# A change to a kernel

A Trainium2 kernel in raw Bass. Each change is traced through the code before it is run; then its result is given, and at the end why.

## The inputs

From the reference program:

~~~python
D_MODEL = 1024
BATCH = 1
SEQ = 512
DEPTH = 2
MLA_HEADS = 8
MLA_Q_LORA = 256
MLA_KV_LORA = 128
MLA_NOPE = 64
MLA_ROPE = 32
MLA_V = 64
MLA_WIDTH = MLA_HEADS * MLA_V
DIFF_HEADS = 4
DIFF_HEAD_DIM = 64
DIFF_WIDTH = DIFF_HEADS * 2 * DIFF_HEAD_DIM
DIFF_ROT = DIFF_HEAD_DIM // 4
ROPE_THETA = 500000.0
Q_BLOCK = 128
DEEPNORM_ALPHA = (2 * DEPTH) ** 0.25
DEEPNORM_BETA = (8 * DEPTH) ** -0.25
LN_EPS = 1e-5
RMS_EPS = 1e-6
IN_SPLITS = (MLA_Q_LORA, MLA_KV_LORA, MLA_ROPE, MLA_WIDTH,
             DIFF_WIDTH, DIFF_WIDTH, DIFF_WIDTH, DIFF_WIDTH, 2 * D_MODEL)
IN_COLS = sum(IN_SPLITS)
SSM_WIDTH = 512
SSM_GROUP = 16
SSM_GROUPS = SSM_WIDTH // SSM_GROUP
SSM_STATE = 64
LOG_DT_MIN = math.log(1e-3)
LOG_DT_MAX = math.log(1e-1)
ATTN_HEADS = 8
HEAD_DIM = 64
ATTN_WIDTH = ATTN_HEADS * HEAD_DIM
D_FF = 2816
FFN_RES = 0.5
N_SUB = 3
IN_WIDTH = SSM_WIDTH + 3 * ATTN_WIDTH + ATTN_HEADS + 2 * D_MODEL
_drawn_inputs = setup_inputs
def setup_inputs(seed=0):
    out = dict(first_inputs(seed))
    for name, value in second_inputs(seed + 1).items():
        if name != "x":
            out[name + "_2"] = value
    return out
def setup_inputs(seed=0):
    import zlib
    import numpy as np
    out = dict(_drawn_inputs(seed))
    spreads = {}
    factors = {'g_q': 8.0,
     'w_q_up': 3.417,
     'g_kv': 8.0,
     'w_kv_up': 3.075,
     'diff_lambda': 2.829,
     'g_diff': 8.0,
     'w_branch_a': 3.06,
     'b_merge': 8.0,
     'mod_b_2': 2.9,
     'norm_pre_2': 4.306,
     'norm_post_2': 5.621,
     'ssm_a_re_2': 200.0,
     'ssm_a_im_2': 65.64,
     'ssm_log_dt_2': 80.832,
     'ssm_b_re_2': 118.52,
     'ssm_b_im_2': 114.736,
     'ssm_c_re_2': 126.632,
     'ssm_c_im_2': 125.856}
    for name, (base, spread) in spreads.items():
        noise = np.random.default_rng([zlib.crc32(name.encode()), seed]).standard_normal(out[name].shape)
        drawn = base * np.exp(spread * noise) if base else spread * noise
        out[name] = __import__('jax').numpy.asarray(drawn.astype(out[name].dtype))
    for name, factor in factors.items():
        out[name] = (out[name] * factor).astype(out[name].dtype)
    return out
~~~

## The kernel

This version passes the check below. Parts that the changes do not touch are left out, as marked.

~~~python
import math
import numpy as np
import concourse.bass as bass
from concourse import mybir
from contextlib import ExitStack
F32 = mybir.dt.float32
F32R = mybir.dt.float32r
ALU = mybir.AluOpType
ACT = mybir.ActivationFunctionType
AX = mybir.AxisListType
P = 128
D = 1024
T = 512
DEPTH = 2
KT = D // P
# ... lines 16 to 35 left out
SW, SG, SN, SP_ = 512, 16, 16, 64
# ... lines 37 to 43 left out
NSUB = 3
MODC = NSUB * 3 * D
CH = 8
# ... lines 47 to 79 left out
class Ring:
    def __init__(self, raw, hi, lo):
        self.raw, self.hi, self.lo = raw, hi, lo
    def signals(self, sem):
        own = Ring(self.raw, self.hi, self.lo)
        own.load = [sem(f"w_load{s}") for s in range(RING)]
        own.hi_done, own.lo_done, own.used = sem("w_hi_done"), sem("w_lo_done"), sem("w_used")
        return own
class Signals:
    def __init__(self, nc, ctx, ring, tag):
        self.nc, self.ctx, self.tag, self.sems = nc, ctx, tag, []
        self.ring = ring.signals(self.sem)
        self.evac = [self.sem(f"evacuated{b}") for b in range(8)]
# ... lines 93 to 120 left out
def values(nc, pe, ring, b0, xh, xl, out, after=None):
# ... lines 122 to 153 left out
def first_block(nc, block, mem, consts, own, prev, after, bank, xT, xh, xl, l, w_in, g_q, w_q_up, g_kv, w_kv_up,
# ... lines 155 to 157 left out
    ring, evac, s_x, sem = own.ring, own.evac, own.x_ready, own.sem
# ... lines 159 to 177 left out
    SG = mem("SG", [P, 2 * TT, T], F32)
# ... lines 179 to 233 left out
    B_OUT = B_BB + NG1 + 1 + 4 * (KT - NG1 - 1)
    B_END = B_OUT + KT
# ... lines 236 to 268 left out
    before = [max((d for d in range(i) if slot_of[d] is not None and slot_of[d] == slot_of[i]), default=-1) for i in range(NCH)]
    load_at, at = [], 0
    for i in range(NCH):
# ... lines 272 to 276 left out
        load_at.append(min(at, B_END))
# ... lines 278 to 286 left out
    used, turn = [0] * 8, {}
    def hold(label, b):
        turn[label] = (b, used[b])
        used[b] += 1
    if prev is None:
# ... lines 292 to 335 left out
    turns = {n: [g for g in range(NGR) if turned_after[g] == n] for n in range(B_VD, B_END)}
# ... lines 337 to 362 left out
    own.used, own.end, own.spreads, own.s_spread = used, B_END, 2 + HD, s_spread
# ... lines 364 to 366 left out
    def free(pe, label):
        b, k = turn[label]
        if k:
            pe.wait_ge(evac[b], k)
        elif prev is not None:
            pe.wait_ge(prev.evac[b], prev.used[b])
        return bank[b]
    def held(label):
        return bank[turn[label][0]]
    def read(ins, label):
        return ins.then_inc(evac[turn[label][0]], 1)
    def wait_read(eng, label):
        b, k = turn[label]
        eng.wait_ge(evac[b], k + 1)
# ... lines 381 to 389 left out
    def _(sp):
# ... lines 391 to 404 left out
        def modulation(i):
# ... lines 406 to 408 left out
            elif i < 3:
                sp.wait_ge(s_cn, 3)
                sp.wait_ge(s_sums, 1)
            elif i < FIRST_CH:
                sp.wait_ge(ring.used, B_VD)
            elif slot < 7:
# ... lines 415 to 429 left out
        if prev is None:
# ... lines 431 to 434 left out
        for n in range(B_END):
            if n < RING and prev is not None:
                sp.wait_ge(prev.ring.lo_done, prev.end + n - (RING - 1))
            if n == B_QD:
                if prev is not None:
                    sp.wait_ge(prev.s_spread, prev.spreads)
# ... lines 441 to 447 left out
            if n == 2 * RING:
                if prev is not None:
                    sp.wait_ge(prev.ring.used, prev.end)
# ... lines 451 to 458 left out
        for i in range(NCH):
            if load_at[i] == B_END:
                modulation(i)
    @block.gpsimd
    def _(pool):
        if prev is None:
# ... lines 465 to 468 left out
        for n in range(B_END):
            if n < RING and prev is not None:
                pool.wait_ge(prev.ring.used, prev.end + n - (RING - 1))
            split_lo(nc, pool, ring, n, n % 4, width(n))
    @block.tensor
    def _(pe):
# ... lines 475 to 485 left out
        if prev is None:
# ... lines 487 to 702 left out
        def tile_sums(m):
            total, square = ((free(pe, x) if m == 0 else held(x)) for x in ("mean", "square"))
            deviated(pe, m)
            last = packed_sums(nc, total, xT[:, m, :], ones[:, 2, 0:32], m == 0, m == KT - 1)
# ... lines 707 to 711 left out
        for m in range(4, KT):
# ... lines 713 to 715 left out
            for k in range(KT):
                if m == 4 and k == 2:
                    nc.tensor.matmul(free(pe, "near"), ones[:, 1, :], xT[:, 0, :], start=True, stop=True).then_inc(s_stat, 1)
# ... lines 719 to 729 left out
    def _(act):
        def hi(n):
            if n < B_END:
# ... lines 733 to 735 left out
        if prev is None:
# ... lines 737 to 854 left out
        def hi_next(n):
            if after is not None:
                act.wait_ge(ring.used, B_END + n - (RING - 1))
                split_hi(nc, act, after.ring, n, 0, n, BLK)
        for m in range(KT):
# ... lines 860 to 866 left out
            nc.scalar.activation(lnq[m % 4][:, :], xT[:, m, :], ACT.Square).then_inc(s_act, 1)
        wait_read(act, "square")
        nc.scalar.activation(lstd[:, :], lvar[:, :], ACT.Sqrt, bias=eps[:, 2:3]).then_inc(s_std, 1)
        for m in range(KT):
            act.wait_ge(s_norm, m + 1)
            nc.scalar.activation(xT[:, m, :], xT[:, m, :], ACT.Identity, bias=vcol[:, V_LB + m:V_LB + m + 1]).then_inc(s_final, 1)
            if after is not None:
                act.wait_ge(s_final, m + 1)
                nc.scalar.activation(xh[:, m, :], xT[:, m, :], ACT.Copy).then_inc(s_high, 1)
# ... lines 876 to 878 left out
    def _(dve):
        step = Count(s_dve)
        V = nc.vector
        if prev is None:
            for i in range(KT):
                dve.wait_ge(s_xhi, i + 1)
                V.tensor_tensor(xl[:, i, :], held(("in", i)), xh[:, i, :].bitcast(F32), ALU.subtract).then_inc(s_x, 1)
                read(V.tensor_copy(xT[:, i, :], held(("in", i))), ("in", i))
# ... lines 887 to 894 left out
        V.tensor_reduce(lsum[:, :], lprod[:, :, :], AX.X, ALU.add).then_inc(s_lsum, 1)
# ... lines 896 to 898 left out
        def small_root(n, x, label, e):
# ... lines 900 to 904 left out
            read(V.scalar_tensor_tensor(y, held(label)[:, 0:k], e, y, ALU.add, ALU.mult), label)
            wait_read(dve, label)
            step.done(dve, V.tensor_scalar(y, y, -0.5, 1.5, ALU.mult, ALU.add))
# ... lines 908 to 910 left out
        step.done(dve, V.scalar_tensor_tensor(cs[:, :], cs[:, :], 1.0, vcol[:, V_C:V_C + KT], ALU.add, ALU.mult))
# ... lines 912 to 915 left out
        def rotate(x, label, r, cos, sin):
# ... lines 917 to 919 left out
            return V.tensor_tensor(x, x, tmp[r, :], ALU.add)
# ... lines 921 to 946 left out
        def chunk(i):
# ... lines 948 to 950 left out
            for k in range(2):
# ... lines 952 to 955 left out
                else:
                    ins = V.scalar_tensor_tensor(macc[:, :], w, cc, macc[:, :], ALU.mult, ALU.add)
# ... lines 958 to 969 left out
        def half_chunk(h):
# ... lines 971 to 977 left out
            else:
                dve.wait_ge(s_hused, h)
                ins = V.scalar_tensor_tensor(macc_c[:, :], w, cc, macc_c[:, :], ALU.mult, ALU.add)
            ins.then_inc(s_hused, 1)
        def gated(i):
            label = ("ga", i) if i < 4 else ("gb", i - 4)
            dve.wait_ge(s_th, i + 1)
            read(V.scalar_tensor_tensor(SG[:, i, :], SG[:, i, :], 1.0, held(label)[:, :], ALU.add, ALU.mult), label)
# ... lines 986 to 1017 left out
        def probs_d(j):
# ... lines 1019 to 1024 left out
            V.scalar_tensor_tensor(a[:, :], b[:, :], rinv[:, 1, 2 * j + 1:2 * j + 2], a[:, :], ALU.mult, ALU.add).then_inc(s_p, 1)
# ... lines 1026 to 1033 left out
        def taken(n):
# ... lines 1035 to 1037 left out
            if kind == "ba":
# ... lines 1039 to 1041 left out
                read(V.scalar_tensor_tensor(G1[m][:, :], G1[m][:, :], 1.0, held(label)[:, :], ALU.add, ALU.mult), label)
                wait_read(dve, label)
            if kind == "bb":
# ... lines 1045 to 1048 left out
                read(V.scalar_tensor_tensor(b[:, :], b[:, :], 1.0, held(label)[:, :], ALU.add, ALU.mult), label)
                wait_read(dve, label)
                step.done(dve, V.tensor_tensor(a[:, :], a[:, :], b[:, :], ALU.add))
# ... lines 1052 to 1090 left out
        def residual(m):
            dve.wait_ge(ring.used, B_OUT + m + 1)
            label = ("out", m)
            if m < 4:
                read(V.scalar_tensor_tensor(xT[:, m, :], xT[:, m, :], ALPHA, held(label)[:, :], ALU.mult, ALU.add), label)
            else:
                read(V.tensor_tensor(xT[:, m, :], xT[:, m, :], held(label)[:, :], ALU.add), label)
# ... lines 1098 to 1103 left out
        for m in range(4):
            residual(m)
# ... lines 1106 to 1114 left out
        for m in range(4):
            wait_read(dve, ("out", m))
            V.tensor_tensor(xT[:, m, :], xT[:, m, :], near, ALU.subtract).then_inc(s_dev, 1)
        for m in range(4, KT):
            ins = V.scalar_tensor_tensor(xT[:, m, :], xT[:, m, :], ALPHA, near, ALU.mult, ALU.subtract)
# ... lines 1120 to 1125 left out
        for m in range(4, KT):
            residual(m)
            if m == 6:
                mod_columns(NGR - 2)
            if m < 6:
                late_chunks(B_OUT + m + 1)
        mod_columns(NGR - 1)
        dve.wait_ge(s_stat, 2)
        read(V.tensor_copy(lmean[:, :], held("mean")[:, 0:P]), "mean")
        wait_read(dve, "mean")
        step.done(dve, V.tensor_tensor(lvar[:, :], lmean[:, :], lmean[:, :], ALU.mult))
        dve.wait_ge(s_stat, 3)
        read(V.tensor_tensor(lvar[:, :], held("square")[:, 0:P], lvar[:, :], ALU.subtract), "square")
        wait_read(dve, "square")
        dve.wait_ge(s_std, 2 + HD)
        step.done(dve, V.reciprocal(lstd[:, :], lstd[:, :]))
        step.done(dve, V.tensor_tensor(lnew[:, :], lstd[:, :], lstd[:, :], ALU.mult))
        step.done(dve, V.scalar_tensor_tensor(lnew[:, :], lvar[:, :], LN_EPS, lnew[:, :], ALU.add, ALU.mult))
        step.done(dve, V.tensor_scalar(lnew[:, :], lnew[:, :], -0.5, 1.5, ALU.mult, ALU.add))
        V.tensor_tensor(lstd[:, :], lstd[:, :], lnew[:, :], ALU.mult).then_inc(s_root, 1)
        dve.wait_ge(s_root, 2 + HD)
        V.scalar_tensor_tensor(lmean[:, :], lmean[:, :], -1.0, lstd[:, :], ALU.mult, ALU.mult).then_inc(s_root, 1)
        def normalise(m):
            x, g = xT[:, m, :], vcol[:, V_LG + m:V_LG + m + 1]
            ins = V.scalar_tensor_tensor(x, x, g, held("rstd")[:, :], ALU.mult, ALU.mult)
            if m == KT - 1:
                read(ins, "rstd")
                wait_read(dve, "rstd")
            else:
                step.done(dve, ins)
            if m == 0:
                dve.wait_ge(s_spread, 4 + HD)
            V.scalar_tensor_tensor(x, held("moved")[:, :], g, x, ALU.mult, ALU.add).then_inc(s_norm, 1)
        def low_next(m):
            if after is not None:
                dve.wait_ge(s_high, m + 1)
                V.tensor_tensor(xl[:, m, :], xT[:, m, :], xh[:, m, :].bitcast(F32), ALU.subtract).then_inc(after.x_ready, 1)
        dve.wait_ge(s_spread, 3 + HD)
        for m in range(KT):
            normalise(m)
            if m:
                low_next(m - 1)
        dve.wait_ge(s_norm, KT)
        low_next(KT - 1)
        read(V.memset(lnew[:, 0:1], 0.0), "moved")
LN2 = math.log(2.0)
LN2_HI = float(np.float32(0.693359375))
LN2_LO = LN2 - LN2_HI
TWO_PI = 2 * math.pi
PI2_A = 6.28125
PI2_B = 0.0019350051879882812
PI2_C = TWO_PI - PI2_A - PI2_B
ROUND = 12582912.0
PI_IN = 3.1415925
SECOND_SIGNALS = (
# ... lines 1181 to 1187 stand in the diff
    chunk_out=4, y_turned=4, gelu_square=4, gelu_arg=4, gelu_tanh=4, skip_added=4, z_split=4, f_split=1,
    f_logits=1, f_biased=1, f_exp=1, f_log=1, cum_ready=1, scores=HF * TT, maxima=HF * TT, probs=HF * TT,
    turned=HF * TT, attended=HF, o_high=HF // 2, merged=KT)
class SecondSignals(Signals):
    def __init__(self, nc, ctx, ring, tag, layer, mixer):
        Signals.__init__(self, nc, ctx, ring, tag)
# ... lines 1194 to 1200 stand in the diff
    ident, mask, ones, eps, u_dram, g_dram = consts
    ring, evac, s, since = own.ring, own.evac, own.s, own.since
    EXITS = 2 if after is None else NSUB
    E0 = 0 if prev is None else 1
    GP = NG // 2
    V_MB, V_NP, V_NQ, V_FB, NV = 0, 72, 96, 120, 121
    vrow = mem("vrow2", [P, P], F32)
    vcol = mem("vcol2", [P, P], F32)
    H2 = 32 + HF
    fb, modc, pre_s, ms, posts = carried
    post_s, post_next = (posts[i % 2] for i in (l, l + 1))
    prow = mem("prow", [P, P], F32)
    pcol = mem("pcol", [P, 3, GP], F32)
    ldt = mem("ldt", [P, 2], F32)
    Br, Bi = mem("Br", [P, GP, SG], F32), mem("Bi", [P, GP, SG], F32)
    fw = mem("fw", [P, KT, HF], F32)
    macc = [mem(f"th{i}", [P, T], F32) for i in range(2)]
    sqt = [mem(f"sqt{i}", [P, T], F32) for i in range(2)]
    acc, roots = mem("acc2", [P, T], F32), mem("rstd", [P, 4, P], F32)
    warm = mem("warm", [P, 1], F32)
    post_r, pre_r = roots[:, 0, :], roots[:, 1, :]
    ms_t = mem("ms_t", [P, P], F32, over="tables_sb", skip=8 * P)
    th = macc
    PX = macc + sqt
    dmat = mem("dmat", [P, CH, SG], F32, over="ones")
    Bbr, Bbi = mem("Bbr", [P, GP + 1, SG], F32), mem("Bbi", [P, GP + 1, SG], F32)
    ident_r, mask_r = mem("ident_r", [P, P], F32R, over="vrow2"), mem("mask_r", [P, P], F32R, over="prow")
    pick = mem("pick", [P, HF], F32R)
    mem.align()
    big = mem.at
    HH = mem("HH", [P, FT, T], F32R)
    HL = mem("HL", [P, FT, T], F32R)
    rows_out = mem("rows_out", [P, TT, D], F32, over="HH")
    y = mem("y", [P, KT, T], F32, over="xh")
    ysq = [mem(f"ysq{i}", [P, T], F32, over="xl", skip=4 * T * i) for i in range(2)]
    ycr = [mem(f"ycr{i}", [P, T], F32, over="xl", skip=4 * T * (2 + i)) for i in range(2)]
    tot = {x: mem(f"tot_{x}", [P, T], F32, over="xl", skip=4 * T * (4 + i)) for i, x in enumerate(("sq", "ysq", "ycr"))}
    mem.at = big
    QT = mem("QT2", [P, HF // 2, T], F32)
    KTr = mem("KT2", [P, HF // 2, T], F32)
    VT = mem("VT", [P, TT, SW], F32)
    Cr, Ci = mem("Cr", [P, GP, 9, SG], F32), mem("Ci", [P, GP, 9, SG], F32)
    Kn = mem("Kn", [P, CH, P], F32)
    Btr, Bti = mem("Btr", [P, GP, P], F32), mem("Bti", [P, GP, P], F32)
    Mt = mem("Mt", [P, NG, P], F32)
    us = mem("us", [P, 4, CH, NC], F32)
    PWr, PWi = mem("PWr", [P, CH, GP], F32), mem("PWi", [P, CH, GP], F32)
    places = dict(w1=0, w2=1, re=2, ex=3, co=4, s1=5, a=6, b=7, fr=8, fi=9, tx=10, dt=11, em1=11, kf=12, y=12, m2=12,
                  r=13, x=13, cm1=13, k=14, n=14, sh=14, ki=15, yr=15)
    def home(x):
        i = places[x]
        return dict(over="vcol2", skip=64 * i) if i < 8 else dict(over="ones", skip=64 * i)
# ... lines 1253 to 1285 left out
    used, turn = [0] * 8, {}
    def hold(label, b):
        turn[label] = (b, used[b])
        used[b] += 1
    def hold_loop(label, banks, times):
        turn[label] = {b: used[b] for b in banks}
        for b in banks:
            used[b] += times
    if prev is None:
# ... lines 1295 to 1306 left out
            hold((q, t), t)
    hold("f", 4)
    for t in range(4):
        hold(("v", t), t)
    NF = 2 * KT
    NFA = 10
    parts = [(f, range(a, b)) for i in range(0, NF - NFA, 3) for f, cuts in
             zip(range(NFA + i, NFA + i + 3), ((0, 3, 6, 8), (0, 3, 6, 8), (0, 4, 8))) for a, b in zip(cuts, cuts[1:])]
    hold(("g", 0), 0)
    hold(("g", 1), 1)
    for i in range(2):
        hold(("kt", i), 2 + i)
    for i in range(8):
        hold(("bt", i), 4 + i % 4)
    for i in range(2):
        hold(("xr", i), 4 + i)
        hold(("xi", i), 6 + i)
    for f in range(2, NFA):
        hold(("g", f), f % 4 if f < NFA - 2 else f - NFA + 8)
    NI = HF * TT
    NS = NI // 2
    YS = 2
    for f in range(NFA, NF):
        hold(("g", f), 7)
    for j in range(2 * YS + 16):
        hold(("t", j), 4)
    for i in range(4):
        hold(("y", i), 5)
    for i in range(4):
        hold(("yt", i), 5)
    for j in range(NI):
        hold(("s", j), j % 4)
        if j >= 2 * YS + 16:
            hold(("t", j), 4 + j % 2)
    for p in range(HF // 2):
        hold(("o", p), 6)
    for m in range(KT):
        for i, x in enumerate(("zv", "zg", "ab")):
            hold((x, m), 3 * (m % 2) + i)
    for m in range(KT):
        hold(("mo", m), m % 4)
    for label, b in (("sq1", 7), ("ysq1", 6), ("ycr1", 5), ("post1", 4), ("pre2", 7)):
        hold(label, b)
    hold_loop("in1", range(4), FT // 2)
    hold_loop("out1", range(2), KT // 2)
    if after is None:
        hold("sq2", 7)
        hold("post2", 4)
        for k, b in enumerate((0, 1, 2, 3, 5, 6, 7, 0)):
            hold(("out", k), b)
    else:
        hold("vec_next", 5)
# ... lines 1359 to 1364 stand in the diff
    def kept(f):
        return s[f"gate_out{staged[f]}"], 16 * (staged[0:f + 1].count(staged[f]))
    def place(j):
        p, q = divmod(j // 2, TT)
        return p, q, j % 2, 2 * p + j % 2
    def free(pe, label):
        b, k = turn[label]
        if k:
            pe.wait_ge(evac[b], k)
        elif prev is not None:
            pe.wait_ge(prev.evac[b], prev.bank_used[b])
        return bank[b]
    def held(label):
        return bank[turn[label][0]]
    def read(ins, label):
        return ins.then_inc(evac[turn[label][0]], 1)
    def wait_read(eng, label):
        b, k = turn[label]
        eng.wait_ge(evac[b], k + 1)
    def stage(i):
        return (s, i) if i < NSUB else (after.s, 0)
    def taken(i, m):
        if i == 1:
            b, k = turn[("mo", m)]
            return evac[b], k + 1
        return evac[m % 2], turn[f"out{i // 2}"][m % 2] + m // 2 + 1
    B_IN = (0, 44 + 32 + 16 + 32 + 8)
    B_OF = (B_IN[0] + 44, B_IN[1] + 44)
    B_U = B_OF[0] + 32
    B_K, B_Q, B_V, B_G = B_U + 4, B_U + 8, B_U + 12, B_U + 16
    B_MG = B_G + NF
    B_MO = B_MG + 2 * KT
    B_END = B_OF[1] + 32
    assert B_MO + 8 == B_IN[1]
    CUT = [0, 6, 12, 17, 22]
    def lay(ap):
        return ap[bass.ds(l, 1)].rearrange("a (k p) c -> p (a k) c", p=P)
    mix, glu, awo, mwo = lay(mix_w_in), lay(glu_w), lay(attn_w_out), lay(mix_w_out)
    fin = [ffn_w_in[bass.ds(l, 1), i].rearrange("a (k p) c -> p (a k) c", p=P) for i in range(2)]
    fout = [ffn_w_out[bass.ds(l, 1), i].rearrange("a (k p) c -> p (a k) c", p=P) for i in range(2)]
    def rows(ap, layer):
        if len(ap.shape) == 3:
            return ap[bass.ds(layer, 1)].rearrange("a i (k c) -> (a i k) c", c=P)
        return ap[bass.ds(layer, 1)].rearrange("a (k c) -> (a k) c", c=P)
    @block.sync
    def _(sp):
        def parameters():
            sp.dma_start(prow[0:GP, :].rearrange("g (h p) -> g h p", h=2), a_re[bass.ds(l, 1)].rearrange("a (h g) p -> (a g) h p", h=2)).then_inc(s["params_in"], 16)
            sp.dma_start(prow[GP:2 * GP, :].rearrange("g (h p) -> g h p", h=2), a_im[bass.ds(l, 1)].rearrange("a (h g) p -> (a g) h p", h=2)).then_inc(s["params_in"], 16)
            for dst, ap in ((Br, b_re), (Bi, b_im)):
                for h in range(2):
                    sp.dma_start(dst[h * SP_:(h + 1) * SP_, :, :], ap[bass.ds(l, 1), h * GP:(h + 1) * GP].rearrange("a g p n -> p (a g) n")).then_inc(s["params_in"], 16)
# ... lines 1417 to 1419 left out
            for a in range(4):
                own = ssm_d[bass.ds(l, 1)].rearrange("a (h q j m) -> a h q j m", h=2, q=2, j=CH)[:, a // 2, a % 2, :, :]
                sp.dma_start(dmat[32 * a:32 * a + SG, :, :], own.broadcast_to([SG, CH, SG])).then_inc(s["params_in"], 16)
        def ffn(sub):
            def hidden(i):
                for b in range(4):
                    col = i * (2 * P) + (b // 2 * P + b % 2 * FF)
                    cols = bass.ds(col, P) if not isinstance(i, int) else slice(col, col + P)
                    if sub == 0 and isinstance(i, int) and prev is not None:
                        sp.wait_ge(prev.ring.lo_done, B_END - RING + b + 1)
                    fetch(sp, ring, i * 4 + (B_IN[sub] + b), b, fin[sub][:, :, cols])
# ... lines 1431 to 1441 left out
        def gate(f):
            column(B_G + f, (M_GA, M_GB)[f % 2], KT - 1 - f // 2)
# ... lines 1444 to 1456 left out
        for m in range(4):
            column(B_U + m, M_U, m)
        for m in range(4):
            column(B_K + m, M_K, m)
        sp.wait_ge(ring.used, B_U)
# ... lines 1462 to 1472 left out
        uv = u_dram.rearrange("(g n) (s c) -> n s g c", n=SG, s=CH)
        for t in range(CH):
            sp.dma_start(U[t * SG:(t + 1) * SG, :, :], uv[:, t, :, :]).then_inc(s["u_in"], 16)
        def taps(*steps):
            for t in steps:
                for a in range(4):
                    to = Mt[t * SG:(t + 1) * SG, :, 0:(CH - t) * SG].rearrange("p (h q j) c -> p h q j c", h=2, q=2)[:, a // 2, a % 2, :, :]
                    sp.dma_start(to, Kn[32 * a:32 * a + SG, :, t * SG:P]).then_inc(s["m_in"], 16)
        for f in range(10):
            gate(f)
        sp.wait_ge(s["m_cleared"], since["m_cleared"] + 1)
        sp.wait_ge(s["skip_added"], since["skip_added"] + 4)
        for i in range(4):
            taps(2 * i, 2 * i + 1)
            gate(10 + i)
        for f in (14, 15):
            gate(f)
        for i in range(3):
            merge_block(i)
        for i in range(3, 10):
            merge_block(i)
        for f in (10, 11):
            sp.wait_ge(*kept(f))
        for m in range(2, KT):
            if m > 2:
                for i in range(2 * m + 4, 2 * m + 6):
                    if i < 2 * KT:
                        merge_block(i)
                    else:
                        column_out(i - 2 * KT)
            sp.wait_ge(s["merged"], since["merged"] + m - 1)
            for v in range(2):
                sp.dma_start(gr[m % 2 * 2 + v][:, :], g_dram[2 * (KT - 1 - m) + v]).then_inc(s[f"gate_in{m % 2}"], 16)
        for m in range(4, KT):
            column_out(m)
        ffn(1)
        if after is None:
            cuts = (0, 4, 6, 8)
            for a, b in zip(cuts, cuts[1:]):
                for k in range(a, b):
                    wait_read(sp, ("out", k))
                sp.dma_start(out[0][:, a * P:b * P].rearrange("(t p) d -> p t d", p=P), rows_out[:, :, a * P:b * P]).then_inc(s["out_written"], 16)
            sp.wait_ge(s["out_written"], 16 * (len(cuts) - 1))
    def loads(n, b):
        return n // 4 + (min(max((n - B_MG) // 4 + 1, 0), KT // 2) if b % 2 == 0 else 0)
    @block.gpsimd
    def _(pool):
        for b in range(4):
            if prev is not None:
                pool.wait_ge(prev.ring.used, B_END - RING + b + 1)
            split_lo(nc, pool, ring, b, b, BLK)
        def quads(first, end):
# ... lines 1525 to 1538 stand in the diff
            pe.wait_ge(ring.lo_done, n + 1)
            return ring.hi[b], ring.lo[b]
        def product(out, n, b, kt, x, x_lo, wait=None, off=0, k0=0, total=None, at=0):
            wh, wl = weights(n, b)
            total = total or kt
            for k in range(kt):
                if wait is not None:
                    pe.wait_ge(wait, at + k0 + k + 1)
                cc = slice(off + k * P, off + k * P + P)
                last = mm3(nc, out, wh[:, cc], wl[:, cc], x[:, k0 + k, :], x_lo[:, k0 + k, :],
                           k0 + k == 0, k0 + k == total - 1)
            return last
        def products(labels, n0, x, x_lo, at, banks=None):
            banks = banks or [free(pe, label) for label in labels]
            order = [(k, b) for k in range(KT - 2) for b in range(4)] + [(k, b) for b in range(4) for k in (KT - 2, KT - 1)]
            for k, b in order:
                if b == 0:
                    pe.wait_ge(s["h_split"], at + k + 1)
                wh, wl = weights(n0 + b, b) if k == 0 else (ring.hi[b], ring.lo[b])
                cc = slice(k * P, k * P + P)
                last = mm3(nc, banks[b], wh[:, cc], wl[:, cc], x[:, k, :], x_lo[:, k, :], k == 0, k == KT - 1)
                if k == KT - 1:
                    last.then_inc(ring.used, 1)
        def sums(out, x, start, stop):
            for g in range(TT):
                r = slice(32 * g, 32 * g + 32)
                last = nc.tensor.matmul(out[r, 0:P], ones[:, 2, 0:32], x[:, g * P:(g + 1) * P], start=start, stop=stop)
            return last
        def spread_root(n, label, r):
            out = free(pe, label)
            pe.wait_ge(s["root_ready"], n)
            for g in range(TT):
                one_row = ident[:, 32 * g:32 * g + 1].broadcast_to([P, P])
                last = nc.tensor.matmul(out[:, g * P:(g + 1) * P], one_row, r, start=True, stop=True)
            last.then_inc(s["root_spread"], 1)
        def entry_norm():
            out = free(pe, "norm0")
            for k in range(KT):
                pe.wait_ge(s["square"], k + 1)
                sums(out, sqt[k % 2], k == 0, k == KT - 1).then_inc(s["mean_ready" if k == KT - 1 else "square_taken"], 1)
            spread_root(1, "pre0", pre_r)
        def last_sums(i):
            pe.wait_ge(s["y_added"], 6 * i + 6)
            for label, x in ([("ysq", ysq), ("ycr", ycr), ("sq", sqt)] if i < EXITS else [("sq", sqt)]):
                sums(free(pe, f"{label}{i}"), tot[label], True, False)
            for label, x in ([("ysq", ysq), ("ycr", ycr), ("sq", sqt)] if i < EXITS else [("sq", sqt)]):
                if label == "sq":
                    pe.wait_ge(*taken(i, KT - 1))
                else:
                    pe.wait_ge(s["y_square" if label == "ysq" else "y_cross"], 8 * i + KT)
                last = sums(held(f"{label}{i}"), x[(KT - 1) % 2], False, True)
            last.then_inc(s["mean_ready"], 1)
        def exit_norm(i):
            last_sums(i)
            spread_root(2 * i + 2 - E0, f"post{i}", post_r)
            if i < EXITS:
# ... lines 1595 to 1598 left out
        if prev is None:
            turn_vectors("vec", s)
        def ffn(sub):
            if sub == 0 and prev is None:
                entry_norm()
            def hidden(i):
                for b in range(4):
                    pe.wait_ge(evac[b], i + turn[f"in{sub}"][b])
                    n = i * 4 + (B_IN[sub] + b)
                    product(bank[b], n, b, KT, xh, xl).then_inc(ring.used, 1)
            for b in range(4):
                if turn[f"in{sub}"][b]:
                    pe.wait_ge(evac[b], turn[f"in{sub}"][b])
                elif prev is not None:
                    pe.wait_ge(prev.evac[b], prev.bank_used[b])
            products(None, B_IN[sub], xh, xl, 16 * sub, bank[0:4])
            with nc.tensor.Fori(1, FT // 2) as i:
                hidden(i)
            for m in range(KT):
                pe.wait_ge(evac[m % 2], m // 2 + turn[f"out{sub}"][m % 2])
# ... lines 1619 to 1631 left out
        products([("u", t) for t in range(4)], B_U, xh, xl, 8)
# ... lines 1633 to 1647 left out
        def gate(f, ks=range(KT)):
            out = free(pe, ("g", f)) if 0 in ks else held(("g", f))
            wh, wl = weights(B_G + f, f % 4)
# ... lines 1651 to 1788 left out
        if after is None:
            for k in range(KT):
                pe.wait_ge(s["y_sum"], 8 * 2 + k + 1)
                to = free(pe, ("out", k))
                for t in range(TT):
                    last = nc.tensor.transpose(to[:, t * P:(t + 1) * P], xT[:, k, t * P:(t + 1) * P], ident)
                last.then_inc(s["out_turned"], 1)
    @block.scalar
    def _(act):
        def hi(n, i=None, step=0):
            b = n % 4
            if n >= B_END:
                if after is not None:
                    act.wait_ge(ring.used, n - (RING - 1))
                    split_hi(nc, act, after.ring, n - B_END, 0, b, BLK)
# ... lines 1804 to 1811 left out
        def take_y(i, m, src):
            if m >= 3:
                act.wait_ge(s["y_added"], 6 * i + m - 2)
            elif m == 0 and i:
# ... lines 1816 to 1818 left out
            if i < EXITS:
# ... lines 1820 to 1823 left out
        def exit_norm(i):
            act.wait_ge(s["mean_ready"], i + 2 - E0)
            root(post_r, f"sq{i}")
            if i < EXITS:
                act.wait_ge(s["new_mean"], i + 1)
                nc.scalar.activation(pre_r, ms[:, :], ACT.Sqrt, bias=eps[:, 0:1]).then_inc(s["pre_std"], 1)
        def shift(i, k):
# ... lines 1831 to 1835 left out
            nc.scalar.activation(xh[:, k, :], th[k % 2][:, :], ACT.Identity, bias=modc[:, at, 0, k:k + 1]).then_inc(to["h_high"], 1)
# ... lines 1837 to 1844 left out
        if prev is None:
            fetch_vectors(l, s)
        def ffn(sub):
            e = 4 * sub
            b_in, b_of, tin, tout = B_IN[sub], B_OF[sub], turn[f"in{sub}"], turn[f"out{sub}"]
# ... lines 1850 to 1866 left out
            for m in range(KT):
# ... lines 1868 to 1871 left out
                take_y(2 * sub, m, bank[m % 2]).then_inc(evac[m % 2], 1)
# ... lines 1873 to 1885 left out
        if prev is None:
            for k in range(KT):
                if k >= 2:
                    act.wait_ge(s["square_taken"], k - 1)
                nc.scalar.activation(sqt[k % 2][:, :], xT[:, k, :], ACT.Square).then_inc(s["square"], 1)
            act.wait_ge(s["mean_ready"], 1)
            root(pre_r, "norm0")
            for n in range(4):
                hi(B_IN[0] + n)
# ... lines 1895 to 1897 left out
        for t in range(4):
            act.wait_ge(ring.used, B_U + t + 1)
            read(nc.scalar.activation(us[:, t, :, :], held(("u", t)).rearrange("p (c s) -> p s c", s=CH), ACT.Copy), ("u", t))
            hi(B_U + 4 + t)
# ... lines 1902 to 1914 left out
        for t in range(3):
            hi(B_G + t)
        for t in range(4):
            act.wait_ge(ring.used, B_V + 4)
            read(nc.scalar.activation(VT[:, t, :], held(("v", t)), ACT.Copy), ("v", t))
            if t == 0:
                hi(B_G + 3)
        def gate(f):
            act.wait_ge(ring.used, B_G + f + 1)
# ... lines 1924 to 1930 left out
            hi(B_G + 4 + f)
# ... lines 1932 to 2017 left out
        else:
            for k in range(KT):
                act.wait_ge(s["out_turned"], k + 1)
                read(nc.scalar.activation(rows_out[:, :, k * P:(k + 1) * P], held(("out", k)).rearrange("p (t c) -> p t c", t=TT), ACT.Copy), ("out", k))
    @block.vector
    def _(dve):
# ... lines 2024 to 2032 left out
        MUL, ADD, SUB = ALU.mult, ALU.add, ALU.subtract
# ... lines 2034 to 2040 left out
        def take_vectors(layer, label, to, post):
# ... lines 2042 to 2048 left out
            stt(pre_s[:, :, :], modc[:, :, 1, :], 1.0, vcol[:, V_NP:V_NP + 24].rearrange("p (i k) -> p i k", i=NSUB), ADD, MUL)
            tt(post[:, :, :], modc[:, :, 2, :], vcol[:, V_NQ:V_NQ + 24].rearrange("p (i k) -> p i k", i=NSUB), MUL)
            ts(post[:, 0, :], post[:, 0, :], 0.5, MUL)
            V.tensor_scalar(post[:, 2, :], post[:, 2, :], 0.5, None, MUL).then_inc(to["post_ready"], 1)
        if prev is None:
            take_vectors(l, "vec", s, post_s)
        def cross(i, m):
            dve.wait_ge(s["y_scaled"], 8 * i + m + 1)
            to = tot["ycr"] if m == 0 else ycr[m % 2]
            V.tensor_tensor(to[:, :], y[:, m, :], xT[:, m, :], MUL).then_inc(s["y_cross"], 1)
        def added(i, m):
            b, k = taken(i, m)
            if i < EXITS:
                dve.wait_ge(s["y_cross"], 8 * i + m + 1)
                tt(tot["ycr"][:, :], tot["ycr"][:, :], ycr[m % 2][:, :], ADD)
                dve.wait_ge(s["y_square"], 8 * i + m + 1)
                tt(tot["ysq"][:, :], tot["ysq"][:, :], ysq[m % 2][:, :], ADD)
            dve.wait_ge(b, k)
            V.tensor_tensor(tot["sq"][:, :], tot["sq"][:, :], sqt[m % 2][:, :], ADD).then_inc(s["y_added"], 1)
            dve.wait_ge(s["y_added"], 6 * i + m)
        def entry_norm():
            wait_read(dve, "norm0")
            V.reciprocal(pre_r, pre_r).then_inc(s["root_ready"], 1)
            step.done(dve, V.tensor_copy(ms[:, :], held("norm0")[:, 0:P]))
            dve.wait_ge(s["root_spread"], 1)
            at = {}
            def scaled(k):
                ins = V.scalar_tensor_tensor(th[k % 2][:, :], xT[:, k, :], pre_s[:, 0, k:k + 1], held("pre0"), MUL, MUL)
                ins.then_inc(s["scaled"] if k < KT - 1 else evac[turn["pre0"][0]], 1)
            scaled(0)
            for k in range(KT):
                if k + 1 < KT:
                    if k:
                        dve.wait_ge(s["h_split"], k)
                    scaled(k + 1)
                low(0, k)
            dve.wait_ge(s["h_split"], KT)
        def low(i, k):
            to, at = stage(i)
            dve.wait_ge(to["h_high"], 8 * at + k + 1)
            V.scalar_tensor_tensor(xl[:, k, :], th[k % 2][:, :], modc[:, at, 0, k:k + 1], xh[:, k, :].bitcast(F32), ADD, SUB).then_inc(to["h_split"], 1)
        def exit_norm(i):
            label, nxt = f"post{i}", f"pre{i + 1}"
            wait_read(dve, f"sq{i}")
            V.reciprocal(post_r, post_r).then_inc(s["root_ready"], 1)
            if i < EXITS:
                dve.wait_ge(s["root_ready"], 2 * i + 2 - E0)
                a, b = f"ysq{i}", f"ycr{i}"
                read(V.tensor_tensor(ms_t[:, :], held(a)[:, 0:P], post_r, MUL), a)
                wait_read(dve, a)
                read(V.scalar_tensor_tensor(ms_t[:, :], held(b)[:, 0:P], 2.0, ms_t[:, :], MUL, ADD), b)
                wait_read(dve, b)
                tt(ms_t[:, :], ms_t[:, :], post_r, MUL)
                tt(ms[:, :], ms[:, :], ms_t[:, :], ADD)
                V.tensor_scalar(ms[:, :], ms[:, :], 0.0, None, ALU.max).then_inc(s["new_mean"], 1)
                dve.wait_ge(s["pre_std"], i + 1)
                V.reciprocal(pre_r, pre_r).then_inc(s["root_ready"], 1)
            dve.wait_ge(s["root_spread"], 2 * i + 2 - E0)
            at = {}
            def part(k):
# ... lines 2109 to 2114 stand in the diff
            def added(k):
                if k == KT - 1:
                    wait_read(dve, label)
                else:
                    dve.wait_ge(step.sem, at[k])
                V.tensor_tensor(xT[:, k, :], xT[:, k, :], y[:, k, :], ADD).then_inc(s["y_sum"], 1)
            def scaled(k):
                to, to_i = stage(i + 1)
                dve.wait_ge(s["y_sum"], 8 * i + k + 1)
                if k >= 2:
                    dve.wait_ge(to["h_split"], 8 * to_i + k - 1)
                ins = V.scalar_tensor_tensor(th[k % 2][:, :], xT[:, k, :], pre_s[:, to_i, k:k + 1], held(nxt), MUL, MUL)
                ins.then_inc(to["scaled"] if k < KT - 1 else evac[turn[nxt][0]], 1)
            part(0)
            if i == EXITS:
                for k in range(KT):
                    if k + 1 < KT:
                        part(k + 1)
# ... lines 2133 to 2145 stand in the diff
            dve.wait_ge(to["h_split"], 8 * to_i + KT)
        f = {x: t[:, :] for x, t in S.items()}
        are, aim, ld = (pcol[:, i, :] for i in range(3))
        def powers(pairs):
            for i, j in pairs:
                o, a, b = 8 - i - j, 8 - i, 8 - j
                cmul(PW0r[:, o, :], PW0i[:, o, :], PW0r[:, a, :], PW0i[:, a, :], PW0r[:, b, :], PW0i[:, b, :], f["w1"], f["w2"])
        def prepare(m):
            if m == 0:
                dve.wait_ge(s["vectors_turned"], 2)
                read(V.tensor_copy(pcol[:, :, :].rearrange("p i g -> p (i g)"), held("prow")[:, 0:3 * GP]), "prow")
                wait_read(dve, "prow")
                ts(f["kf"], ld, 1 / LN2, MUL)
                ts(f["kf"], f["kf"], ROUND, ADD)
                ts(f["kf"], f["kf"], -ROUND, ADD)
                stt(f["r"], f["kf"], -LN2_HI, ld, MUL, ADD)
                V.scalar_tensor_tensor(f["r"], f["kf"], -LN2_LO, f["r"], MUL, ADD).then_inc(s["r_ready"], 1)
                ts(f["k"], f["kf"], -127.0, ALU.max, 128.0, ALU.min)
                ts(f["k"], f["k"], 127.0, ADD)
                step.done(dve, V.tensor_copy(ki[:, :], f["k"]))
                ts(ki[:, :], ki[:, :], 23, ALU.logical_shift_left)
            if m == 1:
                dve.wait_ge(s["tanh_r"], since["tanh_r"] + 1)
                ts(f["w1"], f["tx"], -1.0, MUL, 1.0, ADD)
                step.done(dve, V.reciprocal(f["w1"], f["w1"]))
                stt(f["w2"], f["tx"], 1.0, f["w1"], ADD, MUL)
                tt(f["dt"], f["w2"], ki[:, :].bitcast(F32), MUL)
                ts(f["re"], are, -1e-4, ALU.min)
                tt(f["y"], aim, f["dt"], MUL)
                V.tensor_tensor(f["x"], f["re"], f["dt"], MUL).then_inc(s["x_ready"], 1)
                dve.wait_ge(s["x_ready"], since["x_ready"] + 1)
                ts(f["n"], f["y"], 1 / TWO_PI, MUL)
                ts(f["n"], f["n"], ROUND, ADD)
                ts(f["n"], f["n"], -ROUND, ADD)
                stt(f["yr"], f["n"], -PI2_A, f["y"], MUL, ADD)
                stt(f["yr"], f["n"], -PI2_B, f["yr"], MUL, ADD)
                stt(f["yr"], f["n"], -PI2_C, f["yr"], MUL, ADD)
                V.tensor_scalar(f["yr"], f["yr"], PI_IN, -PI_IN, ALU.min, ALU.max).then_inc(s["angle_ready"], 1)
            if m == 3:
                dve.wait_ge(s["tanh_x"], since["tanh_x"] + 1)
                ts(f["w1"], f["tx"], -1.0, MUL, 1.0, ADD)
                step.done(dve, V.reciprocal(f["w1"], f["w1"]))
                stt(f["em1"], f["tx"], 2.0, f["w1"], MUL, MUL)
                ts(f["ex"], f["em1"], 1.0, ADD)
                dve.wait_ge(s["sines"], since["sines"] + 2)
                stt(f["cm1"], f["sh"], -2.0, f["sh"], MUL, MUL)
                ts(f["co"], f["cm1"], 1.0, ADD)
                tt(f["w1"], f["em1"], f["co"], MUL)
                tt(f["a"], f["w1"], f["cm1"], ADD)
                tt(f["b"], f["ex"], f["s1"], MUL)
                tt(f["w1"], f["re"], f["re"], MUL)
                tt(f["w2"], aim, aim, MUL)
# ... lines 2198 to 2218 left out
        def ffn(sub):
            part = 2 * sub
            if sub == 0 and prev is None:
                entry_norm()
            tin = turn[f"in{sub}"]
            base = step.n
            def hidden(i):
                step.n = i * 2 + base
                for v in range(2):
                    t = th[v]
                    dve.wait_ge(s["tanh"], i * 2 + (FT * sub + v + 1))
                    V.scalar_tensor_tensor(t[:, :], t[:, :], 1.0, bank[2 * v], ADD, MUL).then_inc(evac[2 * v], 1)
                    dve.wait_ge(evac[2 * v], i + (tin[2 * v] + 1))
                    dve.wait_ge(ring.used, i * 4 + (B_IN[sub] + 2 * v + 2))
                    V.tensor_tensor(t[:, :], t[:, :], bank[2 * v + 1], MUL).then_inc(evac[2 * v + 1], 1)
                    dve.wait_ge(evac[2 * v + 1], i + (tin[2 * v + 1] + 1))
# ... lines 2235 to 2250 left out
            for m in range(KT):
                if part < EXITS:
# ... lines 2253 to 2255 left out
                if 0 < m < KT - 1:
                    added(part, m)
# ... lines 2258 to 2334 left out
        for a in range(4):
            own = Kn[32 * a:32 * a + SG, :, P - SG:P]
            V.tensor_tensor(own, own, dmat[32 * a:32 * a + SG, :, :], ADD).then_inc(s["skip_added"], 1)
# ... lines 2338 to 2427 left out
        for m in range(KT):
            cross(1, m)
            if 0 < m < KT - 1:
                added(1, m)
# ... lines 2432 to 2452 left out
def program(nc, out, arg):
# ... lines 2454 to 2458 left out
    with ctx:
# ... lines 2460 to 2470 left out
        xT = mem("xT", [P, KT, T], F32)
# ... lines 2472 to 2479 left out
        own = [Signals(nc, first_ctx, ring, f"_l{l}") for l in range(DEPTH)]
        block = work.enter_context(nc.Block())
        for l in range(DEPTH):
            mem.at, mem.tag = start, f"_l{l}"
            first_block(nc, block, mem, (ident, rot_a, rot_d, rope_dram, ones, eps), own[l], own[l - 1] if l else None,
                        own[l + 1] if l + 1 < DEPTH else None, bank, xT, xh, xl, l, *(arg[x] for x in FIRST), lam_dram,
# ... lines 2486 to 2488 left out
        numbers = [x.num for signals in own for x in signals.sems]
# ... lines 2490 to 2494 left out
        carried = (mem("fb", [P, 1], F32), mem("modc", [P, NSUB, 3, KT], F32), mem("pre_s", [P, NSUB, KT], F32),
                   mem("ms", [P, P], F32, over="tables_sb", skip=4 * P), [mem(f"post_s{i}", [P, NSUB, KT], F32) for i in range(DEPTH)])
        behind = mem.at
        second_ctx, work = ExitStack(), ExitStack()
        mixer = {x: second_ctx.enter_context(nc.semaphore(x)) for x in MIXER_SIGNALS}
        own = [SecondSignals(nc, second_ctx, ring, f"_s{l}", l, mixer) for l in range(DEPTH)]
        block = work.enter_context(nc.Block())
        for l in range(DEPTH):
            mem.at, mem.tag = behind, f"_s{l}"
            second_block(nc, block, mem, (ident, mask, ones, eps, u_dram, g_dram), own[l], own[l - 1] if l else None,
                         own[l + 1] if l + 1 < DEPTH else None, carried, out, bank, xT, xh, xl, l, *(arg[x] for x in SECOND), mod_cols)
# ... lines 2506 to 2527 left out
~~~

## The check

Each version is built for the chip and then run in the instruction-level simulator with its race detector on. The run must end, and the outputs must be finite and agree with the reference within bounds. A version can fail by a data race, a semaphore race, a deadlock, NaN or inf, wrong values, a read of memory that it has not written, or a refusal by the build. The simulator fills memory that was never written with NaN and refuses most reads of bytes that still belong to an earlier tile. The race detector takes semaphore waits and drains, with what follows from them, as order. Queue order serves between TensorE's matmuls and transposes, except in the row-tile case below; on another engine it does not order a compute instruction's write after an earlier compute instruction's read, whatever the distance. It also counts as data races, when nothing orders them, two engines on one PSUM bank and 32-partition quadrant, reads included; two matmuls from different row tiles of one tiling mode into one bank and quadrant; and two Pool instructions in which different Q7 cores both read or both write the same 16 partitions, the cores being counted from each operand's start partition. A wait on an engine's compute instruction covers its earlier compute instructions. Most reads of SBUF or PSUM bytes last written under another tensor's name are refused, padding included.

## Change 1, to the kernel above

~~~diff
--- before.py
+++ after.py
@@ -1181,7 +1181,7 @@
     "vectors_in", "vectors_turned", "modulation", "h_split", "square", "square_taken", "y_scaled", "y_square",
     "y_cross", "mean_ready", "root_ready", "root_spread", "tanh", "hidden", "m_in", "gate_out0",
     "gate_out1", "gate_in0", "gate_in1", "y_sum", "dve_step", "tables", "pre_std", "post_ready", "scaled", "new_mean",
-    "h_high", "y_added", "out_turned", "out_written")
+    "h_high", "y_added", "y_part", "out_turned", "out_written")
 MIXER_SIGNALS = dict(
     params_in=192, dt_spread=1, tanh_r=1, tanh_x=1, sines=2, r_ready=1, x_ready=1, angle_ready=1, c_rows=64,
     c_turned=2, b_powers=2, b_turned=8, c_powers=2, k_taps=2, m_cleared=1, u_out=16, u_in=128, injected=4, states=4,
@@ -1194,7 +1194,7 @@
         self.s = {x: self.sem(x) for x in SECOND_SIGNALS}
         self.s.update(mixer)
         self.since = {x: n * layer for x, n in MIXER_SIGNALS.items()}
-        self.bank_used = None
+        self.bank_used, self.y_ready = None, None
 def second_block(nc, block, mem, consts, own, prev, after, carried, out, bank, xT, xh, xl, l, mod_b, norm_pre,
                  norm_post, ffn_w_in, ffn_w_out, mix_w_in, forget_b, a_re, a_im, log_dt, b_re, b_im,
                  c_re, c_im, ssm_d, glu_w, attn_w_out, mix_w_out, mod_cols):
@@ -1359,6 +1359,7 @@
         for label, b in (("sq2", 7), ("ysq2", 6), ("ycr2", 5), ("post2", 4), ("pre3", 7)):
             hold(label, b)
     own.bank_used = used
+    own.y_ready = [(evac[turn[f"post{i}"][0]], turn[f"post{i}"][1] + 1) for i in range(NSUB)]
     staged = [0, 0, 0, 0, 0, 1, 0, 1, 0, 1, 0, 1]
     def buffer(f):
         return stg[staged[f]]
@@ -1525,14 +1526,27 @@
             with nc.gpsimd.Fori(0, (end - first) // 4) as i:
                 for b in range(4):
                     split_lo(nc, pool, ring, i * 4 + (first + b), b, BLK)
-        quads(4, B_G + 4)
+        def residual(of, i):
+            for k in range(KT):
+                if k < KT - 1:
+                    pool.wait_ge(of.s["y_part"], 7 * i + k + 1)
+                else:
+                    pool.wait_ge(*of.y_ready[i])
+                nc.gpsimd.tensor_tensor(xT[:, k, :], xT[:, k, :], y[:, k, :], ALU.add).then_inc(of.s["y_sum"], 1)
+        if prev is not None:
+            residual(prev, 2)
+        quads(4, B_U + 4)
+        residual(own, 0)
+        quads(B_U + 4, B_G + 4)
         for b in range(2):
             split_lo(nc, pool, ring, B_G + 4 + b, b, BLK)
         pool.wait_ge(s["b_turned"], since["b_turned"] + 8)
         nc.gpsimd.memset(Mt[:, :, :].rearrange("p g c -> p (g c)"), 0.0).then_inc(s["m_cleared"], 1)
         for b in range(2, 4):
             split_lo(nc, pool, ring, B_G + 4 + b, b, BLK)
-        quads(B_G + 8, B_END)
+        quads(B_G + 8, B_IN[1] + 4)
+        residual(own, 1)
+        quads(B_IN[1] + 4, B_END)
     @block.tensor
     def _(pe):
         def weights(n, b):
@@ -2109,6 +2123,8 @@
                 ins = V.tensor_tensor(y[:, k, :], y[:, k, :], held(label), MUL)
                 if k == KT - 1:
                     read(ins, label)
+                elif i < EXITS:
+                    ins.then_inc(s["y_part"], 1)
                 else:
                     step.mark(ins)
                     at[k] = step.n
@@ -2133,13 +2149,11 @@
                     added(k)
                 dve.wait_ge(s["y_sum"], 8 * i + KT)
                 return
-            added(0)
             dve.wait_ge(s["root_spread"], 2 * i + 3 - E0)
             scaled(0)
             for k in range(KT):
                 if k + 1 < KT:
                     part(k + 1)
-                    added(k + 1)
                     scaled(k + 1)
                 low(i + 1, k)
             to, to_i = stage(i + 1)
~~~

### Trace

1. The hunks, in the diff's order.
   - `SECOND_SIGNALS` gains `y_part`, one semaphore per layer.
   - `SecondSignals` gains a field `y_ready`.
   - After `own.bank_used = used`, `own.y_ready` is filled with three pairs: the evac semaphore of `post0..2` and its count.
   - Pool gains `residual(of, i)`, eight adds of `y[:, k, :]` into `xT[:, k, :]`. It is called as `(prev, 2)` before `quads(4, ...)`, as `(own, 0)` after load `B_U + 3`, and as `(own, 1)` after load `B_IN[1] + 3`.
   - In DVE's `part(k)`, `y_part` replaces `step.mark` for k < 7 when i < EXITS.
   - In DVE's `exit_norm`, `added(0)` and `added(k + 1)` go from the path that continues. They stay for `i == EXITS`.

2. Does the semaphore fit? The tuple now has 8 + 8 + 10 + 5 = 31 names. Two layers give 62, plus 2 x (7 ring + 8 evac + 1 `x_split`) = 32, plus fewer than 50 mixer names. That is below the 256 on the core, of which some are reserved.

3. Are the counts right? `y_part` is incremented for k = 0..6, so seven times an exit.
   - Exit 0: Pool waits 1..7. Exit 1: 8..14. Exit 2 of layer 0: 15..21. The formula `7 * i + k + 1` gives the same.
   - At k = 7, `read(ins, label)` increments evac of bank 4 for `post1` and `post2`, and `turn[...][1] + 1` is the value `wait_read` uses.
   - `post0`'s hold is in left-out lines, but `free(pe, f"post{i}")` unpacks it as a pair, so the tuple form holds.
   - In the last layer EXITS = 2, so exit 2 takes the `step.mark` branch and DVE's `added` remains. `y_sum` gets 16 from Pool and then 8 from DVE, and PE's `8 * 2 + k + 1` waits for the latter. DVE passed `y_sum >= 16` in `scaled(7)` of exit 1 before any of those, so the increments do not compete.

4. Who waits for the moved write? `scaled(k)` has `dve.wait_ge(s["y_sum"], 8 * i + k + 1)`, so each `th` product follows Pool's add of that slice. For k = 7 at exit 0 that is 8, so later DVE reads such as `cross(1, m)` follow all eight adds.
   - In the other direction, earlier DVE reads of `xT` in `cross` precede `part(k)` on DVE, and Pool's `y_part` wait covers them.
   - ACT's `shift` writes `xh[:, k, :]`, the same bytes as `y[:, k, :]` if both start together (`over="xh"`, both [P, KT, T] at 4 bytes). It needs `th` from `scaled(k)`, which has waited for `y_sum`. Pool's read of `y[k]` is therefore finished before the overwrite.

5. Are the Pool operands legal? Both inputs and the output are F32 in SBUF over all 128 partitions, and no PSUM is touched, which the Trainium skill forbids for GpSimd in "PSUM — Partial Sum Buffer". Each core keeps to its own 16 partitions in every add, so no two cores share partitions. The factor in PSUM, `held(label)`, is still read by DVE.

6. Can Pool's place in its queue deadlock?
   - B_IN[0] = 0, B_OF[0] = 44, B_U = 76. `quads(4, 80)` ends with loads 76..79. Their slots are freed by `ring.used` 73..76, all from `ffn(0)`'s products, which come before exit 0.
   - PE then waits on `h_split` for `products(..., B_U, ...)`. That needs `y_sum`, which Pool now gives before it takes load 80. Load 80 needs `used` 77, after the exit, so placing it later costs nothing.
   - B_IN[1] = 132: loads 132..135 need `used` 129..132, all from the `mo` products before exit 1. The same shape holds.
   - For layer 1, its loads 0..3 wait for `prev.ring.used` of B_END - 3..B_END, which `ffn(1)` of layer 0 supplies before its exit.
   - ACT's `hi` for these four loads must be issued before its `shift`s. Those lines are left out. The printed `hi(B_U + 4 + t)` after each `u` read shows that the first four were issued earlier, though not on which side of the exit. No printed line shows a cycle.

7. Under which name does `residual(prev, 2)` read `y`? The helper is inside `second_block`, and its `y` is the closure's `y = mem("y", [P, KT, T], F32, over="xh")`. For l = 1 that call runs after `mem.at, mem.tag = behind, f"_s{l}"`, so the handle belongs to tag `_s1`. The argument `of` replaces only the semaphores: `of.s["y_part"]`, `of.y_ready`, `of.s["y_sum"]`.
   - Who wrote the bytes? Layer 0's `exit_norm(2)`, whose `part(k)` is `V.tensor_tensor(y[:, k, :], y[:, k, :], held(label), MUL)`, with layer 0's `y`, tag `_s0`. Layer 1 writes its own `y` only at its first `take_y`, much later.
   - So Pool's first add in layer 1, k = 0, reads `xh`'s address range through layer 1's `y`, while the last writer was layer 0's `y`.

8. Could both layers share one tensor? The body of `mem` is left out. The printed code separates things that cross layers: `xT`, `xh`, `xl` and the ring are made once, and `carried` holds `fb`, `modc`, `pre_s`, `ms` and the two `posts`. `ms` is decisive, because it has a fixed address, `over="tables_sb", skip=4 * P`. A per-layer `mem` call would give it the same bytes, yet it is made once and handed over. The per-layer tag and this hand-over fit tensors that differ by name. `y` is not in `carried`. In the version before, layer 0's own DVE code did the add with layer 0's `y`, so nothing crossed.

9. Does the order save the read? The waits on `prev`'s semaphores make the values complete, and the addresses agree, so the numbers would be right on silicon. The check refuses most reads of bytes last written under another tensor's name, whatever the ordering. `residual(own, 0)` and `residual(own, 1)` use one layer's handle for writer and reader and are unaffected.

10. Weighing. Counts, order and ring positions hold in the printed lines. The fault left is the cross-layer read of `y` in `residual(prev, 2)`, met on every schedule when layer 1's Pool stream starts its first add. It should be refused as a read of another tensor's data. The remaining doubt is the unseen `mem` and the unseen place of ACT's `hi` calls, whose fault would be a deadlock. The forecast is G.

Verdict before the run: it reads memory that it has not written, or goes out of bounds (chance of passing: 12 in 100).

### Result

The version read memory that it had not written, or went out of bounds.

~~~text
RuntimeError: Attempt to read data for sbuf tensor y_s1_17964 (id: 347) accessed memory that's potentially conflicting with
  - y_s0_10744 (line 2466, 
~~~

## Trying a fix

Step 7 found this: `residual(prev, 2)` reads through the closure's `y`, the message's `y_s1_17964` (id 347), over bytes written as `y_s0_10744`. The rest of the message is cut. The tensor must travel with `of`, like its semaphores; that also serves the two `own` calls.

~~~diff
--- before.py
+++ after.py
@@ -1361,4 +1361,5 @@
     own.bank_used = used
     own.y_ready = [(evac[turn[f"post{i}"][0]], turn[f"post{i}"][1] + 1) for i in range(NSUB)]
+    own.y = y
     staged = [0, 0, 0, 0, 0, 1, 0, 1, 0, 1, 0, 1]
     def buffer(f):
@@ -1533,5 +1534,5 @@
                 else:
                     pool.wait_ge(*of.y_ready[i])
-                nc.gpsimd.tensor_tensor(xT[:, k, :], xT[:, k, :], y[:, k, :], ALU.add).then_inc(of.s["y_sum"], 1)
+                nc.gpsimd.tensor_tensor(xT[:, k, :], xT[:, k, :], of.y[:, k, :], ALU.add).then_inc(of.s["y_sum"], 1)
         if prev is not None:
             residual(prev, 2)
~~~

Layer 1's first Pool adds now read the handle that layer 0's `part(k)` wrote, and `y_s0` keeps its bytes until `shift` writes `xh[:, k, :]`, after `y_sum`. No count or address changes. Layer 0's `residual(own, 0)` and `residual(own, 1)` evidently ran already, since the message names layer 1's tensor. What remains is a later fault in layer 1 or a race that the early stop hid; both look less likely than a pass. Chance of passing: 87 in 100.

The patched version passed the check.

The pass confirms that no deadlock, race or wrong value lay behind the refused read; the patched version was not run on a chip. Both handles name the same bytes, so the program does the same work in the same order, and the patch only quiets the check, by correcting the name. It gives up no overlap and no part of the change. No other printed place needs mending.

## Why change 1 failed

The deciding rule is the check's own: most reads of SBUF or PSUM bytes last written under another tensor's name are refused, whatever the waits. Before the change, each layer's DVE code did the add through its own `y`.

Both handles are placed over `xh` with one shape and dtype, so the address and the order of events are the same in both versions. A chip would read the same finished values (not run), so only the checker objects.

The trace in hindsight. Steps 7 and 9 decided it, and both hold. Recounted: the tuple has 31 names; seven `y_part` increments an exit give 1..7, 8..14 and 15..21; `B_U` is 76 and `B_IN[1]` is 132, so load 80 needs `used` 77 and loads 132..135 need 129..132. Step 2's "7 ring" rests on the left-out `RING`. Step 8 inferred per-layer tensors without the body of `mem`; the message settles that. Step 6 left open where ACT issues `hi` for the first four loads; the patched version has the same Pool placement and passed, so no deadlock lay there.

To carry over. When work at the end of one layer is moved into the next layer's instruction stream, check every tensor that the helper reads, and not only the semaphores: most reads of SBUF or PSUM must go through the handle under which the bytes were last written. A handle made per layer, such as `y`, has to come from the layer that wrote the data; one made once for all layers, such as `xT`, serves as it is if no other tensor is placed over it.
